# A change to a kernel

A Trainium2 kernel in raw Bass. Each change is traced through the code before it is run; then its result is given, and at the end why.

## The inputs

From the reference program:

~~~python
D_MODEL = 1024
BATCH = 1
SEQ = 1024
DEPTH = 1
GRID_W = 64
D_MIX = D_MODEL
GDN_WIDTH = D_MIX // 2
NA_WIDTH = D_MIX - GDN_WIDTH
GDN_HEAD_DIM = 128
GDN_HEADS = GDN_WIDTH // GDN_HEAD_DIM
NA_HEAD_DIM = 64
NA_HEADS = NA_WIDTH // NA_HEAD_DIM
CONV_WIDTH = 5
GDN_CHUNK = 64
GDN_CONV_CH = 3 * GDN_WIDTH
NA_WIN_R = 8
NA_WIN_C = 16
NA_QBLK_C = 16
NA_KSPAN_C = NA_QBLK_C + NA_WIN_C
D_FF = 4 * D_MODEL
DEEPNORM_ALPHA = (2 * DEPTH) ** 0.25
DEEPNORM_BETA = (8 * DEPTH) ** -0.25
LN_EPS = 1e-5
RMS_EPS = 1e-6
SPLIT_POINTS = (3 * GDN_WIDTH, 4 * GDN_WIDTH, 4 * GDN_WIDTH + 2 * GDN_HEADS, 4 * GDN_WIDTH + 4 * GDN_HEADS)
D_IN = 4 * GDN_WIDTH + 4 * GDN_HEADS + 3 * NA_WIDTH
_first_inputs = first_inputs
_narrow_inputs = first_inputs
HEAD_DIM = 64
N_HEADS = 8
N_KV_HEADS = 2
GQA_GROUP = N_HEADS // N_KV_HEADS
ATTN_WIDTH = N_HEADS * HEAD_DIM
KV_WIDTH = N_KV_HEADS * HEAD_DIM
CONV_WIDTH_2 = D_MODEL - ATTN_WIDTH
MIX_WIDTH = ATTN_WIDTH + CONV_WIDTH_2
WINDOW = 128
def setup_inputs(seed=0):
    out = dict(first_inputs(seed))
    for name, value in second_inputs(seed + 1).items():
        if name != "x":
            out[name + "_2"] = value
    for name, value in third_inputs(seed + 2).items():
        if name != "x":
            out[name + "_3"] = value
    return out
def setup_inputs(seed=0):
    import zlib
    import numpy as np
    out = dict(_drawn_inputs(seed))
    spreads = {}
    factors = {'meta_tokens_3': 5.038,
     'norm_mix_w_3': 3.19,
     'b_gate_3': 5.749,
     'gla_norm_w_3': 17.429,
     'norm_mlp_w_3': 8.0}
    for name, (base, spread) in spreads.items():
        noise = np.random.default_rng([zlib.crc32(name.encode()), seed]).standard_normal(out[name].shape)
        drawn = base * np.exp(spread * noise) if base else spread * noise
        out[name] = jnp.asarray(drawn.astype(out[name].dtype))
    for name, factor in factors.items():
        out[name] = (out[name] * factor).astype(out[name].dtype)
    return out
~~~

## The kernel

This version passes the check below. Parts that the changes do not touch are left out, as marked.

~~~python
from contextlib import ExitStack
import numpy as np
import concourse.bass as bass
from concourse import mybir
F32 = mybir.dt.float32
F32R = mybir.dt.float32r
I32 = mybir.dt.int32
ALU = mybir.AluOpType
ACT = mybir.ActivationFunctionType
AX = mybir.AxisListType
P = 128
D = 1024
DC = D // P
T = 1024
HALF = 512
TC = T // P
FF = 4 * D
FG = 512
NG = FF // FG
META = 16
# ... lines 21 to 26 stand in the diff
ROWS = T // GRID
KR, KC = 8, 16
COLS1, COLS2, COLS3 = 3600, 1792, 3088
# ... lines 30 to 44 left out
CONSTS = {}
_n = 0
for _name, _w in [("ident", 128), ("ones", 128), ("ones_half", 128), ("fold", 64)]:
    CONSTS[_name] = (_n, _w)
    _n += _w
NCONST = _n
GDN_LEVELS = 7
# ... lines 52 to 61 stand in the diff
    out = np.zeros((P, 20, P), np.float32)
    for d in range(2):
        below = (r > s) if d == 0 else (r < s)
        out[:, 10 * d] = (r <= s) if d == 0 else (r >= s)
        out[:, 10 * d + 1] = np.where((r <= s) if d == 0 else (r >= s), 0.0, -1e30)
        out[:, 10 * d + 2] = np.where(below, 0.0, -1e30)
# ... lines 68 to 76 left out
def build_program(nc, g):
    ctx = ExitStack()
    with ctx:
        base = -(-nc.sbuf_base // 64) * 64
        end = nc.sbuf_usable_end // 64 * 64
        class Region:
            def __init__(self, start, stop):
                self.at, self.stop = start, stop
            def take(self, name, shape, dt=F32):
                size = -(-4 * int(np.prod(shape[1:])) // 32) * 32
                assert self.at + size <= self.stop, (name, self.at + size - self.stop)
                t = nc.alloc_sbuf_tensor_at(name, shape, dt, offset=self.at)
                self.at += size
                return t
        def sem(name):
            return ctx.enter_context(nc.semaphore(name))
        def param(name, j=0, n=1):
            return params[:, bass.ds(j + PARAMS[name][0], n)]
        def const(name):
            return consts[:, CONSTS[name][0]:CONSTS[name][0] + CONSTS[name][1]]
        keep = Region(base, end)
        xT = keep.take("xT", [P, DC, T])
# ... lines 99 to 107 left out
        a_hi = lin.take("a_hi", [P, DC, TM], F32R)
        a_lo = lin.take("a_lo", [P, DC, TM], F32R)
# ... lines 110 to 113 left out
        mixT = Region(ops_end, mix_end).take("mixT", [P, DC, T])
        tmp = Region(mix_end, end)
        metaT = tmp.take("metaT", [P, DC, META])
# ... lines 117 to 122 stand in the diff
        staged = [stage_tiles.take(f"staged{s}", [P, TM]) for s in range(2)]
        ps = ctx.enter_context(nc.psum_tensor("ps", [P, 8, HALF], F32))
        def banks(b, n=2):
# ... lines 126 to 129 left out
        mm_done = [sem(f"mm_done{s}") for s in range(2)]
        ps_free = [sem(f"ps_free{s}") for s in range(2)]
        stored = [sem(f"stored{s}") for s in range(2)]
        loaded = sem("loaded")
# ... lines 134 to 137 left out
        mix_ready = sem("mix_ready")
# ... lines 139 to 141 left out
        def linear(kind, weights, pairs, h=None, tail=False, n=T, bias=False):
# ... lines 143 to 152 left out
        proj1 = linear("proj", g["w_in1"], padded(COLS1) // 256, h=g["h1"], tail=True)
        out1 = linear("out", g["w_out1"], 4)
        mlp1 = linear("mlp", g["w_mlp1"], 4 * NG, bias=True)
        proj2 = linear("proj", g["w_in2"], padded(COLS2) // 256, h=g["h2"])
        out2 = linear("out", g["w_out2"], 4)
        mlp2 = linear("mlp", g["w_mlp2"], 4 * NG, bias=False)
        proj3 = linear("proj", g["w_in3"], padded(COLS3) // 256, h=g["h3"], tail=True, n=TM)
        out3 = linear("out", g["w_out3"], 4)
        mlp3 = linear("mlp", g["w_mlp3"], 4 * NG, bias=False)
# ... lines 162 to 164 left out
        def layer_read(eng, st):
            for s in range(2):
                eng.wait_ge(ps_free[s], st.k0 + st.pairs + 1)
# ... lines 168 to 171 left out
        def linear_sp(sp, st):
            first = TM - st.n
# ... lines 174 to 188 left out
            if st.kind == "proj":
                store(0, 2 * P * (st.pairs - 1), st.k0 + st.pairs - 1)
                if not st.tail:
                    store(1, 2 * P * (st.pairs - 1) + P, st.k0 + st.pairs - 1)
        def split_hi(act, s, k):
            act.wait_ge(w_landed[s], 16 * k + 16)
            act.wait_ge(mm_done[s], k + 1)
            nc.scalar.activation(w_hi[s][:, :], w_raw[s][:, :], ACT.Copy).then_inc(w_hi_done[s], 1)
        def split_lo(dve, s, k):
            dve.wait_ge(w_hi_done[s], k + 1)
            nc.vector.tensor_tensor(w_lo[s][:, :], w_raw[s][:, :], w_hi[s][:, :].bitcast(F32),
# ... lines 200 to 213 stand in the diff
        def proj_pe(pe, st):
# ... lines 215 to 221 stand in the diff
                unit_mm(0, st.n).then_inc(mm_done[0], 1)
                unit_wait(pe, 1, k)
                nc.tensor.matmul(ps[:, 4, 0:P], w_hi[1][:, 0:P], a_hi[:, 0, META:META + P], start=True, stop=True)\
                    .then_inc(mm_done[1], 1)
        def proj_act(act, st):
            def unit(s, k, q, whole=True):
                split_hi(act, s, k + 1)
                act.wait_ge(mm_done[s], k + 2)
                if not whole:
                    nc.scalar.activation(tick[:, 7:8], param("zero"), ACT.Copy).then_inc(ps_free[s], 1)
# ... lines 232 to 247 left out
        def proj_stored(eng, st):
            for s in range(2):
                eng.wait_ge(stored[s], 16 * (st.q0[s] + st.pairs - (st.tail and s == 1)) + 16)
        def mix_split_act(act, i):
            for c in range(DC):
                nc.scalar.activation(a_hi[:, c, META:TM], mixT[:, c, :], ACT.Copy).then_inc(mix_hi, 1)
        def mix_split_dve(dve, i):
            for c in range(DC):
                dve.wait_ge(mix_hi, DC * i + c + 1)
# ... lines 257 to 267 stand in the diff
                    split_hi(act, s, p + (st.k0 + 1))
        def out_dve(dve, st):
            with dve.Fori(0, st.pairs) as p:
                for s in range(2):
                    chunk = xT[:, bass.ds(2 * p + s, 1), :].rearrange("p o t -> p (o t)")
                    split_lo(dve, s, p + (st.k0 + 1))
                    dve.wait_ge(mm_done[s], p + (st.k0 + 2))
                    nc.vector.tensor_tensor(chunk, chunk, banks(4 * s), ALU.add).then_inc(ps_free[s], 1)
        def mlp_pe(pe, st):
# ... lines 277 to 283 stand in the diff
                    for k in range(FG // P):
                        if j == 0:
                            pe.wait_ge(hid_ready, 4 * gr + (4 * NG * st.m0 + k + 1))
                        for c in range(2):
                            for i, (w, a) in enumerate(three(s, h_hi, h_lo)):
# ... lines 289 to 293 left out
                    last.then_inc(mm_done[s], 1)
        def mlp_act(act, st):
            def group(gr, final=False):
                for j in range(4):
# ... lines 298 to 302 left out
                    bias = param("b1", 4 * gr + j) if st.bias else 0.0
# ... lines 304 to 313 left out
        def mlp_dve(dve, st):
            def group(gr, final=False):
                for j in range(4):
# ... lines 317 to 323 left out
                    nc.vector.tensor_tensor(h_lo[:, j, :], u_sq[s][:, :], h_hi[:, j, :].bitcast(F32),
                                            ALU.subtract).then_inc(hid_ready, 1)
                for j in range(4):
                    s = j % 2
                    k = 4 * gr + (st.k0 + 2 + j // 2)
                    if not (final and j >= 2):
                        split_lo(dve, s, k + 1)
                    dve.wait_ge(mm_done[s], k + 2)
                    two = xT[:, 2 * j:2 * j + 2, :].rearrange("p c t -> p (c t)")
                    nc.vector.tensor_tensor(two, two, banks(4 * s, 4), ALU.add).then_inc(ps_free[s], 1)
            with dve.Fori(0, NG - (st.next is None)) as gr:
# ... lines 335 to 340 stand in the diff
        n_summed = sem("n_summed")
        n_ln = sem("n_ln")
        n_rstd = sem("n_rstd")
# ... lines 344 to 406 stand in the diff
                nc.vector.scalar_tensor_tensor(out, m.x[:, c, :], param(m.gamma, c), n_rs[:, 0:m.n],
# ... lines 408 to 414 stand in the diff
                    plus = param(m.plus, c) if m.plus else param("zero")
                    nc.vector.tensor_scalar(val, val, m.scale, plus, ALU.mult, ALU.add).then_inc(res_scaled, 1)
            if not m.split:
                for c in range(DC):
                    scale(c)
                return
            scale(0)
            for c in range(1, DC):
# ... lines 423 to 442 stand in the diff
        g_kt = gop.take("g_kt", [P, TC, GH, P])
        g_vt = gop.take("g_vt", [P, TC, GH, P])
# ... lines 445 to 447 left out
        G_LOG, G_CUM, G_TOT, G_BETA, G_NEGDEC, G_KDEC, G_LAST, G_TMP = range(8)
# ... lines 449 to 509 left out
                last = nc.tensor.transpose(ps[:, 0, c * 16:(c + 1) * 16], g_ab[:, c * P:(c + 1) * P], const("ident")[0:16, 0:16])
# ... lines 511 to 515 left out
            nc.tensor.matmul(ps[:, 2, 0:64], const("ones"), gate(G_LOG), start=True, stop=True).then_inc(gg_sum, 1)
        def gdn_gates_dve(dve):
            steps = [0]
            def step(ins):
                steps[0] += 1
                ins.then_inc(gg, 1)
                dve.wait_ge(gg, steps[0])
# ... lines 523 to 525 left out
            bias = param("dt_bias", 0, 8).rearrange("p (d h) -> p d h", d=2)
# ... lines 527 to 536 left out
            for d in range(2):
                ins = nc.vector.scalar_tensor_tensor(g_gates[:, G_LOG, d], g_gates[:, G_TMP, d], -1.0,
# ... lines 539 to 562 left out
        def gdn_prep_dve(dve):
# ... lines 564 to 567 left out
            with dve.Fori(0, GH) as h:
                for j in range(3):
                    dve.wait_ge(gp_in[j], 16 * h + 16)
                    dve.wait_ge(gp_end, h + 1)
                    for tap in range(NT):
                        w = param("conv_w", h * NT + (j * GH * NT + tap))
                        src = g_in[j][:, tap:tap + T]
                        if tap == 0:
                            ins = nc.vector.tensor_scalar(g_act[j][:, :], src, w, None, ALU.mult)
                        else:
                            dve.wait_ge(gp_tap, 3 * (NT - 1) * h + (j * (NT - 1) + tap))
                            ins = nc.vector.scalar_tensor_tensor(g_act[j][:, :], src, w, g_act[j][:, :],
                                                                 op0=ALU.mult, op1=ALU.add)
                        ins.then_inc(gp_tap if tap < NT - 1 else gp_free[j], 1)
# ... lines 582 to 586 left out
        def gdn_prep_act(act):
            nc.scalar.activation(g_rs[0][:, 0:1], param("zero"), ACT.Copy).then_inc(gp_end, 1)
            with act.Fori(0, GH) as h:
# ... lines 590 to 595 stand in the diff
                for j in range(2):
                    act.wait_ge(gp_sum, 2 * h + (j + 1))
                    nc.scalar.activation(g_rs[j][:, :], banks(2 * j), ACT.Ln, bias=param("eps6")).then_inc(gp_ln, 1)
                for j in range(2):
                    act.wait_ge(gp_ln, 2 * h + (j + 1))
                    nc.scalar.activation(g_rs[j][:, :], g_rs[j][:, :], ACT.Exp, scale=-0.5).then_inc(gp_rs, 1)
# ... lines 602 to 616 left out
                        last = nc.tensor.matmul(ps[:, 2 * j + b, :], const("ones"), g_sq[j][:, b * HALF:(b + 1) * HALF],
                                                start=True, stop=True)
# ... lines 619 to 621 left out
                    last = nc.tensor.transpose(banks(6)[:, c * P:(c + 1) * P], g_act[2][:, c * P:(c + 1) * P], const("ident"))
# ... lines 623 to 625 left out
                    last = nc.tensor.transpose(banks(4)[:, c * P:(c + 1) * P], g_kn[:, c * P:(c + 1) * P], const("ident"))
# ... lines 627 to 659 left out
                    nc.tensor.matmul(ps[:, 4 * d, :], const("ones"), four(g_gu[d][:, :, :]), start=True, stop=True)\
# ... lines 661 to 731 left out
        def gdn_loop_dve(dve):
# ... lines 733 to 735 left out
            with dve.Fori(0, TC) as n:
# ... lines 737 to 750 left out
                for d in range(2):
                    dve.wait_ge(gs["gam"], once(n, d))
                    dve.wait_ge(gs["kk"], once(n, d))
                    for h in range(GH):
                        ins = nc.vector.scalar_tensor_tensor(g_A[d][:, h, :], pbank(4 * d + 1)[:, h, :], gcol(G_BETA, n, d, h),
# ... lines 756 to 763 left out
                    nc.vector.tensor_tensor(g_D[d][:, :, :], ident4, g_off[d][:, 0], ALU.subtract).then_inc(gs["D"], 1)
# ... lines 765 to 776 left out
                for d in range(2):
# ... lines 778 to 780 left out
                    for h in range(GH):
                        ins = nc.vector.scalar_tensor_tensor(g_A[d][:, h, :], pbank(4 * d)[:, h, :], gcol(G_NEGDEC, n, d, h),
# ... lines 783 to 786 left out
                for d in range(2):
# ... lines 788 to 791 left out
                    for h in range(GH):
                        ins = nc.vector.scalar_tensor_tensor(g_S[d][:, h, :], g_S[d][:, h, :], gcol(G_LAST, n, d, h),
# ... lines 794 to 810 left out
        def gdn_out_pe(pe):
            for h in range(GH):
# ... lines 813 to 815 left out
                for b in range(2):
                    last = nc.tensor.matmul(ps[:, 2 * (h % 2) + b, :], const("ones"), g_osq[h % 2][:, b * HALF:(b + 1) * HALF],
                                            start=True, stop=True)
                last.then_inc(go_sum, 1)
        def gdn_out_act(act):
# ... lines 821 to 826 stand in the diff
                    act.wait_ge(go_sum, h - 1)
                nc.scalar.activation(g_osq[h % 2][:, :], mixT[:, h, :], ACT.Square).then_inc(go_sq, 1)
# ... lines 829 to 831 left out
                nc.scalar.activation(g_ors[h % 2][:, :], banks(2 * (h % 2)), ACT.Ln, bias=param("eps6"), scale=1.0 / P)\
                    .then_inc(go_ln, 1)
                act.wait_ge(go_ln, h + 1)
                nc.scalar.activation(g_ors[h % 2][:, :], g_ors[h % 2][:, :], ACT.Exp, scale=-0.5).then_inc(go_rs, 1)
# ... lines 836 to 845 left out
        at = {name: sem(f"at_{name}") for name in at_names}
# ... lines 847 to 888 left out
                    last = nc.tensor.transpose(ps[:, i % 2, c * P:(c + 1) * P], n_vT[:, c, GRID * i:GRID * i + P], const("ident"))
# ... lines 890 to 901 left out
                        last = nc.tensor.transpose(ps[:, 4 + c % 2, t * P:(t + 1) * P], n_s[:, c, t * P:(t + 1) * P], const("ident"))
# ... lines 903 to 918 left out
                    last = nc.tensor.matmul(ps[:, 7, c * GRID:(c + 1) * GRID], n_z[:, c, :], const("fold"), start=True, stop=True)
# ... lines 920 to 930 left out
        def na_act(act):
# ... lines 932 to 935 left out
            def row(r, r0, dr0):
                for j, (rows, block) in enumerate(diagonals(n_zq, GRID)):
                    ins = nc.scalar.activation(block, n_q[rows, :, bass.ds(r * GRID, GRID)], ACT.Copy)
# ... lines 939 to 1001 left out
        HQ, KV, GQ, HD, WIN = 8, 2, 4, 64, 128
# ... lines 1003 to 1052 left out
                last = nc.tensor.transpose(banks(4)[:, c * P:(c + 1) * P], s_vT[:, c * P:(c + 1) * P], const("ident"))
# ... lines 1054 to 1059 left out
                    last = nc.tensor.matmul(ps[:, 2 * (j % 2) + b, :], const("ones_half"), s_qsq[j % 2][:, b * HALF:(b + 1) * HALF],
                                            start=True, stop=True)
# ... lines 1062 to 1141 left out
        def swa_act(act):
            act.wait_ge(s_pads, 1)
            act.wait_ge(sq_done, NQK)
            def block(n, first):
                for v in range(KV):
                    ins = nc.scalar.activation(s_zq[HD * v:HD * v + HD, :, v, :], s_q[HD * v:HD * v + HD, :, bass.ds(n * P, P)], ACT.Copy)
# ... lines 1148 to 1198 left out
        CK, CC = 31, 4
# ... lines 1200 to 1204 left out
        c_load, c_sig, c_tap, c_conv, c_sum, c_cen, c_sq, c_sqs, c_ln, c_rstd, c_norm, c_silu, c_end = (
            sem(f"c_{name}") for name in ["load", "sig", "tap", "conv", "sum", "cen", "sq", "sqs", "ln", "rstd", "norm", "silu", "end"])
        c_sqt = c_gate[0:2]
        def conv_sp(sp):
            sp.wait_ge(at["bias"], a0["bias"] + 16 * 2 + 2)
            sp.wait_ge(sq_done, NQK)
            for j in range(CC):
                row = HQ * HD + 2 * P + j * P
                sp.dma_start(c_pad[j][:, CK - 1:], g["h2"][row:row + P, :]).then_inc(c_load, 16)
                sp.dma_start(c_gate[j][:, :], g["h2"][row + CW:row + CW + P, :]).then_inc(c_load, 16)
        def conv_act(act):
# ... lines 1216 to 1221 stand in the diff
            for j in range(CC):
                dve.wait_ge(c_sig, j + 1)
                nc.vector.tensor_tensor(c_pad[j][:, CK - 1:], c_pad[j][:, CK - 1:], c_gate[j][:, :], ALU.mult).then_inc(c_conv, 1)
            n = 0
            for tap in range(CK):
                for j in range(CC):
                    y, src, w = mixT[:, CC + j, :], c_pad[j][:, tap:tap + T], param("conv_w_2", j * CK + tap)
                    if tap == 0:
                        dve.wait_ge(c_conv, j + 1)
                        nc.vector.tensor_scalar(y, src, w, param("conv_b_2", j), ALU.mult, ALU.add).then_inc(c_tap, 1)
# ... lines 1232 to 1239 left out
                    last = nc.tensor.matmul(ps[:, b, :], const("ones"), mixT[:, CC + j, b * HALF:(b + 1) * HALF],
                                            start=(j == 0), stop=(j == CC - 1))
# ... lines 1242 to 1246 left out
                        last = nc.tensor.matmul(ps[:, 2 + 2 * i + b, :], const("ones"), c_sqt[j % 2][:, b * HALF:(b + 1) * HALF],
                                                start=(j == 0), stop=(j == CC - 1))
                    last.then_inc(c_sqs, 1)
        def conv_norm_act(act):
            for i in range(2):
                for j in range(CC):
                    act.wait_ge(c_cen if i == 0 else c_silu, j + 1)
                    if CC * i + j >= 2:
                        act.wait_ge(c_sqs, CC * i + j - 1)
                    nc.scalar.activation(c_sqt[j % 2][:, :], mixT[:, CC + j, :], ACT.Square).then_inc(c_sq, 1)
                act.wait_ge(c_sqs, CC * i + CC)
                nc.scalar.activation(c_rs[:, :], banks(2 + 2 * i), ACT.Ln, bias=param("eps6"), scale=1.0 / CW).then_inc(c_ln, 1)
                act.wait_ge(c_ln, i + 1)
                nc.scalar.activation(c_rs[:, :], c_rs[:, :], ACT.Exp, scale=-0.5).then_inc(c_rstd, 1)
                if i == 0:
# ... lines 1262 to 1267 stand in the diff
                y = mixT[:, CC + j, :]
                nc.vector.scalar_tensor_tensor(y, banks(0), -1.0 / CW, y, op0=ALU.mult, op1=ALU.add).then_inc(c_cen, 1)
            for i in range(2):
                dve.wait_ge(c_rstd, i + 1)
                for j in range(CC):
                    y = mixT[:, CC + j, :]
                    nc.vector.scalar_tensor_tensor(y, y, param("cln_g" if i == 0 else "cout_g", j), c_rs[:, :],
                                                   op0=ALU.mult, op1=ALU.mult).then_inc(c_norm if i == 0 else c_end, 1)
        LP, LK, LV = 2, 64, P
        GATE = 1.0 / 16.0
# ... lines 1278 to 1344 left out
                last = nc.tensor.transpose(ps[0:META, 6, h * P:(h + 1) * P], l_v[:, h, 0:META], const("ident"))
# ... lines 1346 to 1348 left out
                last = nc.tensor.transpose(ps[0:META, 7, j * P:(j + 1) * P], l_ke[:, j, 0:META], const("ident"))
# ... lines 1350 to 1356 left out
        def gla_prep_act(act):
            act.wait_ge(l_load, 112)
            act.wait_ge(l_gate, 1)
            for j in range(LP):
                nc.scalar.activation(l_t[:, j, META:TM], banks(3 * j), ACT.Identity, bias=param("b_gate", j))
                nc.scalar.activation(l_t[:, j, 0:META], ps[:, 3 * j + 2, 0:META], ACT.Identity, bias=param("b_gate", j)).then_inc(l_gate, 1)
            for c in range(TC):
                act.wait_ge(l_tr, c + 1)
                nc.scalar.activation(l_vt[:, c, :], ps[:, 6 + c % 2, :], ACT.Copy).then_inc(l_trc, 1)
            act.wait_ge(l_tr, TC + 1)
            nc.scalar.activation(l_vm[:, :], ps[0:META, 6, :], ACT.Copy).then_inc(l_trc, 1)
            act.wait_ge(l_gate, 4)
            nc.scalar.activation(l_a[:, :, :], l_a[:, :, :], ACT.Exp).then_inc(l_gate, 1)
            act.wait_ge(l_gate, 5)
# ... lines 1371 to 1376 stand in the diff
            nc.scalar.activation(l_ket[0:META, :, :].rearrange("p j x -> p (j x)"), ps[0:META, 7, 0:LP * P], ACT.Copy).then_inc(l_meta, 1)
        def gla_prep_dve(dve):
            proj_stored(dve, proj3)
            layer_read(dve, proj3)
# ... lines 1381 to 1406 left out
        def l_chunk(t, n, first=0):
# ... lines 1408 to 1433 left out
                    last = nc.tensor.transpose(ps[:, 6, j * P:(j + 1) * P], l_ke[:, j, :], const("ident"))
# ... lines 1435 to 1452 left out
                    last = nc.tensor.transpose(ps[:, 6, h * P:(h + 1) * P], l_o[:, h, :], const("ident"))
                last.then_inc(l_turn, 1)
        def gla_act(act):
            act.wait_ge(l_end, 1)
            with act.Fori(0, TC) as n:
# ... lines 1458 to 1460 left out
                nc.scalar.activation(l_small[:, L_LAST, 0:LP].unsqueeze(2), l_b[:, :, bass.ds(n * P + (META + P - 1), 1)], ACT.Exp,
                                     scale=GATE).then_inc(l_dec, 1)
# ... lines 1463 to 1486 left out
        def gla_dve(dve):
            scale = float(LK) ** -0.5
            dve.wait_ge(l_end, 1)
            with dve.Fori(0, TC) as n:
# ... lines 1491 to 1497 left out
                def away(l):
# ... lines 1499 to 1503 left out
                    for j in range(LP):
                        view = b[:, j, :].rearrange("p (n x) -> p n x", x=2 * m)
                        r = view[:, :, m - 1:m].to_broadcast([P, P // (2 * m), 2 * m])
                        ins = nc.vector.tensor_tensor(e[:, j, :].rearrange("p (n x) -> p n x", x=2 * m), view, r, ALU.subtract)
# ... lines 1508 to 1567 left out
        def short_dve(dve):
            for j in range(CC):
# ... lines 1570 to 1573 left out
                for tap in range(SK):
                    src, w = k_c[j % 2][:, META - SK + 1 + tap:META - SK + 1 + tap + T], param("conv_w_3", j * SK + tap)
                    if tap == 0:
                        ins = nc.vector.tensor_scalar(y, src, w, None, ALU.mult)
                    else:
                        dve.wait_ge(c_tap, K_TAP + SK * j + tap)
                        ins = nc.vector.scalar_tensor_tensor(y, src, w, y, op0=ALU.mult, op1=ALU.add)
# ... lines 1581 to 1585 left out
        def _(sp):
            sp.dma_start(params[:, :], g["params"]).then_inc(loaded, 16)
            sp.dma_start(consts[:, :], g["consts"]).then_inc(loaded, 16)
            sp.dma_start(xT[:, :, :], g["x"]).then_inc(loaded, 16)
            first_pair_sp(sp, proj1)
            linear_sp(sp, proj1)
# ... lines 1592 to 1595 left out
            linear_sp(sp, out1)
            linear_sp(sp, mlp1)
            linear_sp(sp, proj2)
            swa_sp(sp)
            conv_sp(sp)
            linear_sp(sp, out2)
            linear_sp(sp, mlp2)
            layer_read(sp, mlp2)
            sp.dma_start(metaT[:, :, :], g["meta"]).then_inc(loaded, 16)
            linear_sp(sp, proj3)
            gla_sp(sp)
            short_sp(sp)
            linear_sp(sp, out3)
            linear_sp(sp, mlp3)
            for c in range(DC):
                sp.wait_ge(n_scaled, DC * rms_final.i + c + 1)
                sp.dma_start(g["out"][c], xT[:, c, :]).then_inc(loaded, 16)
            sp.wait_ge(loaded, 16 * (4 + DC))
        @block.tensor
        def _(pe):
            pe.wait_ge(loaded, 48)
# ... lines 1617 to 1623 stand in the diff
            gdn_prep_pe(pe)
            gdn_loop_pe(pe)
            gdn_out_pe(pe)
            na_pe(pe)
# ... lines 1628 to 1639 stand in the diff
            swa_pe(pe)
            conv_norm_pe(pe)
# ... lines 1642 to 1653 stand in the diff
            gla_pe(pe)
# ... lines 1655 to 1666 stand in the diff
            norm_act(act, ln_in)
            proj_act(act, proj1)
# ... lines 1669 to 1676 left out
            out_act(act, out1)
            layer_read(act, out1)
# ... lines 1679 to 1686 stand in the diff
            swa_prep_act(act)
            swa_act(act)
            conv_act(act)
            conv_norm_act(act)
            act.wait_ge(c_end, CC)
            mix_split_act(act, 1)
            out_act(act, out2)
            layer_read(act, out2)
            norm_act(act, rms_mlp2)
            mlp_act(act, mlp2)
            layer_read(act, mlp2)
            act.wait_ge(loaded, 64)
            norm_act(act, rms_meta)
            norm_act(act, rms_mix3)
            proj_act(act, proj3)
            layer_read(act, proj3)
            gla_prep_act(act)
            gla_act(act)
            act.wait_ge(l_end, TC + 1)
            act.wait_ge(c_end, 2 * CC)
            mix_split_act(act, 2)
            out_act(act, out3)
            layer_read(act, out3)
            norm_act(act, rms_mlp3)
# ... lines 1711 to 1714 left out
        def _(dve):
# ... lines 1716 to 1739 left out
            norm_shifted(dve, ln2)
            norm_dve(dve, rms_mix2)
            proj_dve(dve, proj2)
# ... lines 1743 to 1745 left out
            conv_norm_dve(dve)
            mix_split_dve(dve, 1)
            out_dve(dve, out2)
            layer_read(dve, out2)
            norm_dve(dve, rms_mlp2)
            mlp_dve(dve, mlp2)
            layer_read(dve, mlp2)
            norm_dve(dve, rms_meta)
            norm_dve(dve, rms_mix3)
            proj_dve(dve, proj3)
            gla_prep_dve(dve)
            gla_dve(dve)
            short_dve(dve)
            mix_split_dve(dve, 2)
            out_dve(dve, out3)
            layer_read(dve, out3)
            norm_dve(dve, rms_mlp3)
            mlp_dve(dve, mlp3)
            layer_read(dve, mlp3)
            norm_dve(dve, rms_final)
# ... lines 1766 to 1772 stand in the diff
    bucket = np.where(n < 16, n, np.minimum(large, 31))
    return (np.arange(32)[:, None] == bucket[None, :]).astype(np.float32)
def lay_swa_mask():
    dist = np.arange(P)[:, None] + P - np.arange(2 * P)[None, :]
    seen = (dist >= 0) & (dist < P)
    first = seen & (np.arange(2 * P) >= P)
    return np.where(np.stack([first, seen], 1), 0.0, -1e30).astype(np.float32)
# ... lines 1780 to 1787 left out
def kernel(**inputs):
# ... lines 1789 to 1808 left out
    by_name = {
# ... lines 1810 to 1848 left out
~~~

## The check

Each version is built for the chip and then run in the instruction-level simulator with its race detector on. The run must end, and the outputs must be finite and agree with the reference within bounds. A version can fail by a data race, a semaphore race, a deadlock, NaN or inf, wrong values, a read of memory that it has not written, or a refusal by the build. The simulator fills memory that was never written with NaN and refuses most reads of bytes that still belong to an earlier tile.

## Change 1, to the kernel above

~~~diff
--- before.py
+++ after.py
@@ -21,6 +21,7 @@
 TM = META + T
 ALPHA = 2.0 ** 0.25
 UNIT = 1024
+LOG_EXP = "natural_log_exp_and_others"
 GH = 4
 NH1 = 8
 GRID = 64
@@ -52,10 +53,13 @@
 def lay_consts():
     i = np.arange(P)
     c = np.zeros((P, NCONST), np.float32)
-    c[:, 0:128] = np.eye(P)
-    c[:, 128:256] = 1.0
-    c[:, 256:384] = (i[:, None] // 64) == (i[None, :] // 64)
-    c[:, 384:448] = (i[:, None] % 64) == np.arange(64)[None, :]
+    by_name = {
+        "ident": np.eye(P), "ones": np.ones((P, P)),
+        "ones_half": (i[:, None] // 64) == (i[None, :] // 64),
+        "fold": (i[:, None] % 64) == np.arange(64)[None, :],
+    }
+    for name, (first, width) in CONSTS.items():
+        c[:, first:first + width] = by_name[name]
     return c
 def lay_gdn_consts():
     r, s = np.arange(P)[:, None], np.arange(P)[None, :]
@@ -117,6 +121,8 @@
         n_sq = [tmp.take(f"n_sq{s}", [P, T]) for s in range(2)]
         n_rs = tmp.take("n_rs", [P, T])
         n_y = [tmp.take(f"n_y{s}", [P, T]) for s in range(2)]
+        n_acc = tmp.take("n_acc", [P, T])
+        n_asq = tmp.take("n_asq", [P, T])
         u_act = [tmp.take(f"u_act{s}", [P, T]) for s in range(2)]
         u_sq = [tmp.take(f"u_sq{s}", [P, T]) for s in range(2)]
         stage_tiles = Region(ops_end, mix_end)
@@ -200,14 +206,21 @@
                                     ALU.subtract).then_inc(w_split[s], 1)
         def three(s, hi, lo):
             return (w_hi[s], hi), (w_hi[s], lo), (w_lo[s], hi)
-        def unit_mm(s, n):
+        def unit_mm(s, n, chunk=None):
             spans = [(META, META + HALF), (META + HALF, TM), (0, META)][:3 if n == TM else 2]
             for k in range(DC):
+                if chunk is not None:
+                    chunk(k)
                 for j, (w, a) in enumerate(three(s, a_hi, a_lo)):
                     for b, (t0, t1) in enumerate(spans):
                         last = nc.tensor.matmul(ps[:, 4 * s + b, 0:t1 - t0], w[:, k * P:(k + 1) * P], a[:, k, t0:t1],
                                                 start=(k == 0 and j == 0), stop=(k == DC - 1 and j == 2))
             return last
+        def norm_chunk(pe, st):
+            m = st.norm
+            return lambda k: pe.wait_ge(n_done, DC * m.io + k + 1)
+        def mix_chunk(pe, i):
+            return lambda k: pe.wait_ge(mix_ready, DC * i + k + 1)
         def unit_wait(pe, s, k):
             pe.wait_ge(w_split[s], k + 2)
             pe.wait_ge(ps_free[s], k + 1)
@@ -215,7 +228,7 @@
             with pe.Fori(0, st.pairs - st.tail) as p:
                 for s in range(2):
                     unit_wait(pe, s, p + st.k0)
-                    unit_mm(s, st.n).then_inc(mm_done[s], 1)
+                    unit_mm(s, st.n, None if s else norm_chunk(pe, st)).then_inc(mm_done[s], 1)
             if st.tail:
                 k = st.k0 + st.pairs - 1
                 unit_wait(pe, 0, k)
@@ -257,11 +270,10 @@
                 nc.vector.tensor_tensor(a_lo[:, c, META:TM], mixT[:, c, :], a_hi[:, c, META:TM].bitcast(F32),
                                         ALU.subtract).then_inc(mix_ready, 1)
         def out_pe(pe, st, i):
-            pe.wait_ge(mix_ready, DC * i + DC)
             with pe.Fori(0, st.pairs) as p:
                 for s in range(2):
                     unit_wait(pe, s, p + st.k0)
-                    unit_mm(s, T).then_inc(mm_done[s], 1)
+                    unit_mm(s, T, None if s else mix_chunk(pe, i)).then_inc(mm_done[s], 1)
         def out_act(act, st):
             with act.Fori(0, st.pairs) as p:
                 for s in range(2):
@@ -277,7 +289,7 @@
             with pe.Fori(0, NG) as gr:
                 for j in range(4):
                     unit_wait(pe, j % 2, 4 * gr + (st.k0 + j // 2))
-                    unit_mm(j % 2, T).then_inc(mm_done[j % 2], 1)
+                    unit_mm(j % 2, T, None if j else norm_chunk(pe, st)).then_inc(mm_done[j % 2], 1)
                 for j in range(4):
                     s = j % 2
                     unit_wait(pe, s, 4 * gr + (st.k0 + 2 + j // 2))
@@ -335,6 +347,7 @@
                 group(gr)
             if st.next is None:
                 group(NG - 1, final=True)
+        n_step = sem("n_step")
         n_sum = sem("n_sum")
         n_centred = sem("n_centred")
         n_squared = sem("n_squared")
@@ -344,63 +357,101 @@
         n_scaled = sem("n_scaled")
         n_hi = sem("n_hi")
         n_done = sem("n_done")
-        norms = {"all": 0, "centred": 0, "hi": 0, "split": 0}
+        res_scaled = sem("res_scaled")
+        norms = {"all": 0, "centred": 0, "squares": 0, "steps": 0, "hi": 0, "split": 0}
         class Norm:
-            def __init__(self, x, n, at, gamma, beta=None, eps="eps6", scale=None, plus=None, split=True):
+            def __init__(self, x, n, at, gamma, beta=None, eps="eps6", scale=None, plus=None, split=True, after=None, chained=False):
                 self.x, self.n, self.at, self.gamma, self.beta, self.eps = x, n, at, gamma, beta, eps
-                self.scale, self.plus, self.split = scale, plus, split
+                self.scale, self.plus, self.split, self.after, self.chained = scale, plus, split, after, chained
                 self.shift = beta is not None
-                self.i, self.ic, self.ih, self.io = (norms[key] for key in ("all", "centred", "hi", "split"))
+                self.pre = 0 if after is None else DC - 1 if after.kind == "out" else DC - 2
+                self.steps = self.pre and (self.pre - 1 if self.shift else 2 * self.pre - 1)
+                self.squares = DC if self.shift else DC - self.pre
+                self.i, self.ic, self.iq, self.ip, self.ih, self.io = (
+                    norms[key] for key in ("all", "centred", "squares", "steps", "hi", "split"))
                 norms["all"] += 1
                 norms["centred"] += self.shift
+                norms["squares"] += self.squares
+                norms["steps"] += self.steps
                 norms["hi"] += self.shift or split
                 norms["split"] += split
                 self.spans = [(0, HALF), (HALF, T)] if n == T else [(0, n)]
+        def chunk_final(eng, st, c):
+            if st.kind == "out":
+                eng.wait_ge(ps_free[c % 2], st.k0 + c // 2 + 2)
+            else:
+                eng.wait_ge(ps_free[c // 2 % 2], st.k0 + st.pairs + c // 4)
+        def norm_pool(pool, m):
+            done = [m.ip]
+            def step(out, a, b, op):
+                nc.gpsimd.tensor_tensor(out[:, :], a, b, op).then_inc(n_step, 1)
+                done[0] += 1
+                pool.wait_ge(n_step, done[0])
+            if m.shift:
+                for c in range(m.pre):
+                    chunk_final(pool, m.after, c)
+                    if c:
+                        step(n_acc, m.x[:, 0, :] if c == 1 else n_acc[:, :], m.x[:, c, :], ALU.add)
+                return
+            for c in range(m.pre):
+                chunk_final(pool, m.after, c)
+                step(n_asq if c else n_acc, m.x[:, c, :], m.x[:, c, :], ALU.mult)
+                if c:
+                    step(n_acc, n_acc[:, :], n_asq[:, :], ALU.add)
         def norm_pe(pe, m):
-            if m.beta:
-                for c in range(DC):
-                    for b, (t0, t1) in enumerate(m.spans):
-                        last = nc.tensor.matmul(ps[:, b, 0:t1 - t0], const("ones"), m.x[:, c, t0:t1],
-                                                start=(c == 0), stop=(c == DC - 1))
+            def sums(bank, tile, first, last):
+                for b, (t0, t1) in enumerate(m.spans):
+                    ins = nc.tensor.matmul(ps[:, bank + b, 0:t1 - t0], const("ones"), tile[:, t0:t1], start=first, stop=last)
+                return ins
+            if m.pre:
+                pe.wait_ge(n_step, m.ip + m.steps)
+                sums(0 if m.shift else 2, n_acc, True, False)
+            if m.shift:
+                for c in range(m.pre, DC):
+                    last = sums(0, m.x[:, c, :], c == 0, c == DC - 1)
                 last.then_inc(n_sum, 1)
-            for c in range(DC):
-                pe.wait_ge(n_squared, DC * m.i + c + 1)
-                for b, (t0, t1) in enumerate(m.spans):
-                    last = nc.tensor.matmul(ps[:, 2 + b, 0:t1 - t0], const("ones"), n_sq[c % 2][:, t0:t1],
-                                            start=(c == 0), stop=(c == DC - 1))
-                last.then_inc(n_summed, 1)
-        def norm_act(act, m):
-            for c in range(DC):
-                if m.beta:
-                    act.wait_ge(n_centred, DC * m.ic + c + 1)
-                if c >= 2:
-                    act.wait_ge(n_summed, DC * m.i + c - 1)
-                nc.scalar.activation(n_sq[c % 2][:, 0:m.n], m.x[:, c, :], ACT.Square).then_inc(n_squared, 1)
-            act.wait_ge(n_summed, DC * m.i + DC)
+            for q in range(m.squares):
+                pe.wait_ge(n_squared, m.iq + q + 1)
+                sums(2, n_sq[q % 2], q == 0 and (m.shift or not m.pre), q == m.squares - 1).then_inc(n_summed, 1)
+        def square(act, m, q):
+            c = DC - m.squares + q
+            if q >= 2:
+                act.wait_ge(n_summed, m.iq + q - 1)
+            nc.scalar.activation(n_sq[q % 2][:, 0:m.n], m.x[:, c, :], ACT.Square).then_inc(n_squared, 1)
+        def norm_act(act, m, then=None):
+            if not m.chained:
+                for q in range(m.squares):
+                    if m.shift:
+                        act.wait_ge(n_centred, DC * m.ic + q + 1)
+                    square(act, m, q)
+            act.wait_ge(n_summed, m.iq + m.squares)
             nc.scalar.activation(n_rs[:, 0:m.n], banks(2)[:, 0:m.n], ACT.Ln, bias=param(m.eps), scale=1.0 / D).then_inc(n_ln, 1)
             act.wait_ge(n_ln, m.i + 1)
             nc.scalar.activation(n_rs[:, 0:m.n], n_rs[:, 0:m.n], ACT.Exp, scale=-0.5).then_inc(n_rstd, 1)
-            if not (m.split or m.beta):
+            if not (m.split or m.shift):
                 return
             for c in range(DC):
                 act.wait_ge(n_scaled, DC * m.i + c + 1)
                 hi = a_hi[:, c, m.at:m.at + m.n]
-                if m.beta:
+                if m.shift:
                     if m.split:
                         nc.scalar.activation(hi, m.x[:, c, :], ACT.Identity, bias=param(m.beta, c))
                     nc.scalar.activation(m.x[:, c, :], m.x[:, c, :], ACT.Identity, bias=param(m.beta, c)).then_inc(n_hi, 1)
+                    if then is not None:
+                        act.wait_ge(n_hi, DC * m.ih + c + 1)
+                        square(act, then, c)
                 else:
                     nc.scalar.activation(hi, n_y[c % 2][:, 0:m.n], ACT.Copy).then_inc(n_hi, 1)
         def norm_dve(dve, m):
-            if m.beta:
+            if m.shift:
                 dve.wait_ge(n_sum, m.ic + 1)
                 for c in range(DC):
                     nc.vector.scalar_tensor_tensor(m.x[:, c, :], banks(0)[:, 0:m.n], -1.0 / D, m.x[:, c, :],
                                                    op0=ALU.mult, op1=ALU.add).then_inc(n_centred, 1)
             dve.wait_ge(n_rstd, m.i + 1)
             def scale(c):
-                out = m.x[:, c, :] if m.beta or not m.split else n_y[c % 2][:, 0:m.n]
-                if m.beta:
+                out = m.x[:, c, :] if m.shift or not m.split else n_y[c % 2][:, 0:m.n]
+                if m.shift:
                     dve.wait_ge(n_centred, DC * m.ic + c + 1)
                 elif m.split:
                     dve.wait_ge(n_done, DC * m.io + max(c - 1, 0))
@@ -408,7 +459,7 @@
                                                op0=ALU.mult, op1=ALU.mult).then_inc(n_scaled, 1)
             def low(c):
                 dve.wait_ge(n_hi, DC * m.ih + c + 1)
-                val = m.x[:, c, :] if m.beta else n_y[c % 2][:, 0:m.n]
+                val = m.x[:, c, :] if m.shift else n_y[c % 2][:, 0:m.n]
                 nc.vector.tensor_tensor(a_lo[:, c, m.at:m.at + m.n], val, a_hi[:, c, m.at:m.at + m.n].bitcast(F32),
                                         ALU.subtract).then_inc(n_done, 1)
                 if m.scale:
@@ -423,20 +474,19 @@
                 scale(c)
                 low(c - 1)
             low(DC - 1)
-        res_scaled = sem("res_scaled")
-        def norm_split(eng, m):
-            eng.wait_ge(n_done, DC * m.io + DC)
         def norm_shifted(eng, m):
             eng.wait_ge(n_hi, DC * m.ih + DC)
-        ln_in = Norm(xT, T, META, "ln_in_g", "ln_in_b", "eps5", scale=ALPHA)
-        ln1 = Norm(xT, T, META, "ln1_g", "ln1_b", "eps5", scale=ALPHA, plus="b2")
-        ln2 = Norm(xT, T, META, "ln2_g", "ln2_b", "eps5", split=False)
-        rms_mix2 = Norm(xT, T, META, "mix_g_2")
-        rms_mlp2 = Norm(xT, T, META, "mlp_g_2")
+        ln_in = Norm(xT, T, META, "ln_in_g", "ln_in_b", eps="eps5", scale=ALPHA)
+        ln1 = Norm(xT, T, META, "ln1_g", "ln1_b", eps="eps5", scale=ALPHA, plus="b2", after=out1)
+        ln2 = Norm(xT, T, META, "ln2_g", "ln2_b", eps="eps5", split=False, after=mlp1)
+        rms_mix2 = Norm(xT, T, META, "mix_g_2", chained=True)
+        rms_mlp2 = Norm(xT, T, META, "mlp_g_2", after=out2)
         rms_meta = Norm(metaT, META, 0, "mix_g_3")
-        rms_mix3 = Norm(xT, T, META, "mix_g_3")
-        rms_mlp3 = Norm(xT, T, META, "mlp_g_3")
-        rms_final = Norm(xT, T, META, "final_g", split=False)
+        rms_mix3 = Norm(xT, T, META, "mix_g_3", after=mlp2)
+        rms_mlp3 = Norm(xT, T, META, "mlp_g_3", after=out3)
+        rms_final = Norm(xT, T, META, "final_g", split=False, after=mlp3)
+        for st, m in [(proj1, ln_in), (mlp1, ln1), (proj2, rms_mix2), (mlp2, rms_mlp2), (proj3, rms_mix3), (mlp3, rms_mlp3)]:
+            st.norm = m
         gop = Region(arena, ops_end)
         g_qT = gop.take("g_qT", [P, GH, T])
         g_kT = gop.take("g_kT", [P, GH, T])
@@ -590,6 +640,7 @@
                 for j in range(3):
                     act.wait_ge(gp_free[j], h + 2)
                     nc.scalar.activation(g_act[j][:, :], g_act[j][:, :], ACT.Silu).then_inc(gp_silu, 1)
+                act.preload_act_table_set(LOG_EXP)
                 for j in range(2):
                     act.wait_ge(gp_silu, 3 * h + (j + 1))
                     nc.scalar.activation(g_sq[j][:, :], g_act[j][:, :], ACT.Square).then_inc(gp_sq, 1)
@@ -821,6 +872,7 @@
             act.wait_ge(go_z, 16)
             for h in range(GH):
                 nc.scalar.activation(g_z[:, h, :], g_z[:, h, :], ACT.Silu).then_inc(go_silu, 1)
+            act.preload_act_table_set(LOG_EXP)
             act.wait_ge(gs["end"], 2 * TC + 2)
             for h in range(GH):
                 if h >= 2:
@@ -1216,6 +1268,7 @@
             act.wait_ge(c_load, 32 * CC)
             for j in range(CC):
                 nc.scalar.activation(c_gate[j][:, :], c_gate[j][:, :], ACT.Sigmoid).then_inc(c_sig, 1)
+            act.preload_act_table_set(LOG_EXP)
         def conv_dve(dve):
             for j in range(CC):
                 nc.vector.memset(c_pad[j][:, 0:CK - 1], 0.0)
@@ -1262,6 +1315,7 @@
                     for j in range(CC):
                         act.wait_ge(c_norm, j + 1)
                         nc.scalar.activation(mixT[:, CC + j, :], mixT[:, CC + j, :], ACT.Silu, bias=param("cln_b", j)).then_inc(c_silu, 1)
+                    act.preload_act_table_set(LOG_EXP)
         def conv_norm_dve(dve):
             dve.wait_ge(c_sum, 1)
             for j in range(CC):
@@ -1371,6 +1425,7 @@
             nc.scalar.activation(l_a[:, :, :], l_a[:, :, :], ACT.Ln, bias=param("one")).then_inc(l_gate, 1)
             for h in range(GH):
                 nc.scalar.activation(l_g[:, h, :], l_g[:, h, :], ACT.Silu)
+            act.preload_act_table_set(LOG_EXP)
             act.wait_ge(l_meta, 1)
             nc.scalar.activation(l_ke[:, :, 0:META], l_ke[:, :, 0:META], ACT.Exp, scale=GATE).then_inc(l_meta, 1)
             act.wait_ge(l_meta, 4)
@@ -1617,7 +1672,6 @@
             for s in range(2):
                 nc.tensor.matmul(ps[:, 6 + s, 0:P], const("ones"), const("ones"), start=True, stop=True).then_inc(mm_done[s], 1)
             norm_pe(pe, ln_in)
-            norm_split(pe, ln_in)
             proj_pe(pe, proj1)
             layer_read(pe, proj1)
             gdn_gates_pe(pe)
@@ -1628,12 +1682,10 @@
             out_pe(pe, out1, 0)
             layer_read(pe, out1)
             norm_pe(pe, ln1)
-            norm_split(pe, ln1)
             mlp_pe(pe, mlp1)
             layer_read(pe, mlp1)
             norm_pe(pe, ln2)
             norm_pe(pe, rms_mix2)
-            norm_split(pe, rms_mix2)
             proj_pe(pe, proj2)
             layer_read(pe, proj2)
             swa_prep_pe(pe)
@@ -1642,12 +1694,10 @@
             out_pe(pe, out2, 1)
             layer_read(pe, out2)
             norm_pe(pe, rms_mlp2)
-            norm_split(pe, rms_mlp2)
             mlp_pe(pe, mlp2)
             layer_read(pe, mlp2)
             norm_pe(pe, rms_meta)
             norm_pe(pe, rms_mix3)
-            norm_split(pe, rms_mix3)
             proj_pe(pe, proj3)
             layer_read(pe, proj3)
             gla_prep_pe(pe)
@@ -1655,12 +1705,12 @@
             out_pe(pe, out3, 2)
             layer_read(pe, out3)
             norm_pe(pe, rms_mlp3)
-            norm_split(pe, rms_mlp3)
             mlp_pe(pe, mlp3)
             layer_read(pe, mlp3)
             norm_pe(pe, rms_final)
         @block.scalar
         def _(act):
+            act.preload_act_table_set(LOG_EXP)
             act.wait_ge(loaded, 48)
             for s in range(2):
                 split_hi(act, s, 0)
@@ -1679,8 +1729,7 @@
             norm_act(act, ln1)
             mlp_act(act, mlp1)
             layer_read(act, mlp1)
-            norm_act(act, ln2)
-            norm_shifted(act, ln2)
+            norm_act(act, ln2, then=rms_mix2)
             norm_act(act, rms_mix2)
             proj_act(act, proj2)
             layer_read(act, proj2)
@@ -1766,7 +1815,13 @@
         @block.gpsimd
         def _(pool):
             gdn_loop_pool(pool)
+            norm_pool(pool, ln1)
+            norm_pool(pool, ln2)
+            norm_pool(pool, rms_mlp2)
+            norm_pool(pool, rms_mix3)
             gla_pool(pool)
+            norm_pool(pool, rms_mlp3)
+            norm_pool(pool, rms_final)
 def lay_t5():
     n = np.clip(255 - np.arange(384), 0, None)
     large = 16 + (np.log(np.maximum(n, 1) / 16) / np.log(128 / 16) * 16).astype(np.int32)
~~~

### Trace

1. The hunks in order.
- `LOG_EXP`: a string. `lay_consts`: the same four constants, placed by name.
- `n_acc`, `n_asq`: two [P, T] F32 tiles in `tmp`, 4096 bytes each.
- `unit_mm` gains a `chunk` callback; `norm_chunk` waits on `n_done`, `mix_chunk` on `mix_ready`. `proj_pe`, `out_pe` and `mlp_pe` use them, and `norm_split` goes.
- New semaphore `n_step`; `res_scaled` is created earlier. `Norm` gains `pre`, `steps`, `squares`, `iq`, `ip`.
- `norm_pool` on GpSimd reads xT and writes `n_acc`, `n_asq`. `norm_pe` sums `n_acc` into banks 0-1 or 2-3.
- `norm_act` may square for the next norm (`then`); `rms_mix2` is chained.
- `preload_act_table_set` at seven places; `norm_pool` calls in the gpsimd block.

2. Constants: ident, ones, ones_half and fold start at 0, 128, 256 and 384, with widths 128, 128, 128, 64. The old slices match. Closed.

3. Does `chunk_final` name the right increments? `unit_wait` starts unit k at `ps_free[s] >= k + 1`, so its evacuation makes k + 2. In `out_dve`, chunk c belongs to s = c % 2 and k = k0 + c//2. The wait is k0 + c//2 + 2: chunk 0 gives k0+2, chunk 3 gives k0+3 on s=1, chunk 6 gives k0+5. All agree.
In the last mlp group, second-half unit j has k = k0 + 4(NG-1) + 2 + j//2 and writes chunks 2j and 2j+1. Plus 2, that is k0 + 4NG + j//2. The code waits `st.k0 + st.pairs + c // 4` on s = `c // 2 % 2`, with pairs = 4*NG. Chunk 0: s=0, k0+32. Chunk 3: j=1, s=1, k0+32. Chunk 5: j=2, s=0, k0+33. These agree, and `layer_read` at k0+pairs+1 equals the last one.
Can another increment meet the wait? PE waits for each `ps_free` step before the next unit on that s, so increments are chained. No.

4. `n_step` counts. ln1: pre = 7, shift, steps = 6; the pool steps at c = 1..6, six. ln2: pre = 6, five steps. rms_mlp2: pre = 7, 2*7-1 = 13; c=0 gives one, c=1..6 give two each, 13. rms_mix3: pre = 6, 11. Then rms_mlp3 13, rms_final 11. For `ln_in`, rms_mix2 and rms_meta, `self.pre and ...` is 0. `ip` runs 0, 6, 11, 24, 35, 48 in creation order, which is the pool's call order and PE's. `pe.wait_ge(n_step, m.ip + m.steps)` is reached each time.

5. GpSimd legality and its own ordering. Operands are F32 SBUF tiles on 128 partitions; no PSUM. The Trainium skill (GPSIMD Engine Reference) says consecutive Pool instructions are no barrier between cores; here each `step` waits for its own completion anyway, so `n_acc += n_asq` sees finished bytes. The first write of `n_acc` (c=1 for a shift norm from x0 and x1, c=0 otherwise) precedes any read, and `n_asq` is written at c=1 before its add.

6. Does xT change under the pool? Later DVE additions go to other chunks. For shift norms centring waits `n_sum`, which PE gives after all `n_step`. rms_final writes xT only after `n_rstd`, which depends on PE's sums after `n_step`. Other RMS norms leave xT alone until the next out or mlp additions, later still on PE's queue. Closed by the `n_step` wait.
Is `n_acc` rewritten while PE reads it? The next norm's pool waits on `ps_free` of a stage whose matmuls follow those sums on PE, and matmuls complete in program order. Closed.

7. Does `n_acc` share bytes with a phase tile? Overlays in `tmp` by gdn, na, swa, conv or gla belong to work before out1, out2 or out3. The pool starts only after an out unit is evacuated, which requires all eight `mix_ready` of unit 0. For out2 that follows `act.wait_ge(c_end, CC)`; for out3 `l_end` and `c_end`. For out1 the preceding wait is in left-out lines. `u_act` and `u_sq`, live in the mlp, are taken separately from the same Region. Nothing printed overlaps.

8. PSUM accumulation. ln1: `sums(0, n_acc, True, False)`, then c=7 with start False and stop True. ln2: c=6, 7 likewise. rms_mlp2: squares = 1; n_acc starts banks 2-3, q=0 has start `q == 0 and (m.shift or not m.pre)` = False, stop True, squaring c = 7. rms_mix3: squares = 2, c = 6, 7. ln1's squares use eight with q=0 starting. rms_meta has one span of 16 and pre 0. All eight chunks enter each sum once.

9. Square counters. `iq` runs 0, 8, 16, 24, 32, 33, 41, 43, 44 for the nine norms. ACT waits `n_summed >= iq + q - 1` from q=2, exactly when n_sq[q%2] was consumed; for q<2 the prior norm's complete `n_summed` wait has passed. `n_squared` follows the same numbers.

10. Chained rms_mix2. For each c, ACT waits `n_scaled`, applies Identity in place on xT, waits its own `n_hi`, then squares. At q=2 it waits on PE for q=0; PE has finished `norm_pe(ln2)` because ln2's rstd exists. No cycle. Does the new sum in bank 2 overwrite what Ln of ln2 reads? `n_squared` for q=0 comes after `n_ln` was waited. Is `n_rs` rewritten while DVE scales? Ln for rms_mix2 needs all eight squares, each after `n_scaled`. DVE reads shifted xT after `norm_shifted(dve, ln2)`. Closed.

11. Earlier start of PE on proj and mlp. Unit 0 writes banks 0-1, plus bank 2 in proj3. At k=0 the wait is `n_done >= 8*io + 1`. The first low part comes after `n_rstd`, so Ln has read banks 2-3; all centring reads of bank 0 precede the first scale on DVE's FIFO queue, and `scale` waits `n_centred` too. PSUM_COLLISION needs simultaneous access, so none here. At k, a_lo chunk k is written and DVE waited `n_hi` for a_hi. k=7 gives 8*io+8, the old total. Unit s=1 has no callback but follows unit 0 on PE. In Fori the constant waits stay true. proj3 uses rms_mix3, and rms_meta's `n_done` lies below it, so columns 0:META are written.
Does a later stage lean on the old full wait? `mm_done[0]` of unit 0 implies all eight chunks. The final `res_scaled` follows the eighth `n_done`; the old wait did not cover it either, so its ordering is unaltered.

12. `mix_chunk`: i = 0, 1, 2 with DC*i+k+1; `mix_split_dve` increments once per c. The banks of unit 0 were read by ACT and DVE earlier on their in-order queues. For conv, the last bank 0 readers give `c_cen`, and bank 4-5 reads precede `c_rstd`; both lead to `c_end`. gla has `l_end`. The tail of the na phase is left out, yet its DVE and ACT work precedes the split on both queues.

13. Activation loads: ScalarE's skill page lists `natural_log_exp_and_others` with exp and ln, and Square/Copy are cheap filler. Each preload follows Silu or Sigmoid and precedes Ln or Exp; gla's preload stands before `ACT.Exp`. Loads are placed for functions missing from the set, so Silu at the next `Fori` trip gets its own. The builder's method itself is not printed.

14. Space: `tmp` grows 8192 bytes. Known parts are xT 32768, a_hi and a_lo 66560, mixT 32768, consts 1792, and tmp at 46 KB or so; params, weights and other limits are left out, so no total can be formed. This remains the main uncertainty along with `st.norm = m` on the object that `linear` returns, though `st.next` suggests a mutable one.

15. Weighing: no printed line gives a fault. The riskiest access is the pool's read of xT while DVE still adds to other chunks, closed by `chunk_final` at start and `pe.wait_ge(n_step, m.ip + m.steps)` at end. Next is PE writing bank 0 before the norm ends, closed by `n_done` following `n_rstd`. The forecast is a pass, with space as the residual risk.

Verdict before the run: it passes the check (chance of passing: 84 in 100).

### Result

The version failed with a data race.

~~~text
PsumBankConflict: PSUM bank conflict (core 0): Activation READ(ps) and the earlier PE WRITE(ps) both use PSUM bank 2, partitions 0-31, and nothing orders them: the earlier instruction is PE instruction #11892 and engine Activation is only synchronized with PE instructions through #11891.
Prior Instruction I-3341 :  PE Matmult wait:S[n_step]>=35 out=[dt.float32@ps_set+1024:[[4096, 128], [1, 512]]] in=[dt.float32@n_acc_70_set:[[1024, 128], [1, 512]], dt.float32@consts_57_set+128:[[448, 128], [1, 128]]] start_tensor_calc=True stop_tensor_calc=False tile_size=(128, 128) tile_position=(0, 0) 
Current Instruction I-5536 : ACT Activation wait:S[n_summed]>=41 out=[dt.float32@n_rs_67_set:[[1024, 128], [1, 16]]] in=[dt.float32@ps_set+1024:[[4096, 128], [1, 16]], dt.float32@params_56_set+376:[[379, 128], [1, 1]], 0.0009765625, 0] func=ActivationFunctionType.Ln  update:S[n_ln]++1
~~~

## Trying a fix

The Activation instruction is the `Ln` of rms_meta: 16 columns, waiting `n_summed` >= 33 + 8 = 41, reading bank 2. The PE instruction #11892 is the first matmul of rms_mix3's `sums(0 if m.shift else 2, n_acc, True, False)`; its wait is `n_step` >= 24 + 11 = 35. PE goes straight from `norm_pe(pe, rms_meta)` to `norm_pe(pe, rms_mix3)`, and `n_step` comes from GpSimd, which knows nothing of that read. Formerly the first matmul waited `n_squared`, which ACT gives only after its wait on `n_ln`. The new sum of `n_acc` lost that order. PE must wait for every earlier `Ln`: `n_ln` >= `m.i`, here 6, before that sum. The one guard covers all norms with `pre`; the others still start behind `n_squared`.

~~~diff
--- before.py
+++ after.py
@@ -406,4 +406,5 @@
             if m.pre:
                 pe.wait_ge(n_step, m.ip + m.steps)
+                pe.wait_ge(n_ln, m.i)
                 sums(0 if m.shift else 2, n_acc, True, False)
             if m.shift:
~~~

Each norm raises `n_ln` once, so `m.i` counts exactly the earlier norms, and rms_mix3 waits for 6. The `Ln` of rms_meta needs only sums already issued on PE, so no cycle arises; the next increment needs the guarded sums and is ordered after the wait. The other `pre` norms follow `layer_read` and wait on counts already reached. No space is added. The residual risk is a hidden fault in the later stages or left-out lines. Chance of passing: 90 in 100.

The patched version passed the check.

The run confirms that `pe.wait_ge(n_ln, m.i)` closes the race and that the check finds no second fault behind it; the patched version was not run on a chip. It is a cure. At the five other norms with `pre` it repeats a wait already met, so a wait between the two calls would also do. The cause says "the others still start behind `n_squared`"; that holds for banks 2 and 3, but `ln_in` starts its bank 0 sums without it.

## Why change 1 failed

The rule that two engines may not touch one bank and quadrant unordered comes from the message and from the Trainium skill's PSUM page. By that page a chip raises `PSUM_COLLISION` and reads go wrong when the two overlap; even without overlap, a `start=True` write landing first replaces the meta sum.

The trace in hindsight. No step visited the pair `norm_pe(pe, rms_meta)`, `norm_pe(pe, rms_mix3)`. Step 8 checked only start and stop flags for "rms_mix3: squares = 2, c = 6, 7" and did not ask who still reads bank 2. Step 10 put exactly this question, whether the new sum overwrites what Ln reads, but only for `rms_mix2`, where `n_squared` still guards because `pre` is 0. Steps 4 and 9 hold and had computed both counts; setting them beside each other shows that the Pool count says nothing about ACT's Ln. The printed PE block puts the two norms next to each other with no `layer_read` between them, unlike the other norms with a `pre`. Step 15 therefore ranked the wrong access as riskiest, and its "no printed line gives a fault" is false.

Step 1 also miscounts: `preload_act_table_set` is added at six places, not seven. Step 13 says that each preload follows Silu or Sigmoid, but the one at the start of the scalar block follows neither. Neither slip bears on the fault.

To carry over. When a PE write into a PSUM bank is moved from one engine's semaphore to another's, list the last access to that bank by each other engine before the write, also across the border between two calls, and find the wait that still covers it, since the old wait may have ordered that access only by the way.
